# A change to a kernel

A Trainium2 kernel in raw Bass. Each change is traced through the code before it is run; then its result is given, and at the end why.

## The inputs

From the reference program:

~~~python
D_MODEL = 1024
BATCH = 1
SEQ = 512
DEPTH = 1
DEC_BATCH = 8
DEC_SEQ = 16
PAST_LEN = 128
CHUNK = 64
Q_BLOCK = 128
N_MIXERS = 2
SB_HEADS = 16
SB_HEAD_DIM = D_MODEL // SB_HEADS
RW_HEAD_DIM = 64
RW_HEADS = D_MODEL // RW_HEAD_DIM
DECAY_LORA = 64
AAA_LORA = 64
GATE_LORA = 160
N_EXPERTS = 16
N_GROUPS = 4
EXPERTS_PER_GROUP = N_EXPERTS // N_GROUPS
TOP_K = 2
D_EXPERT = 512
NORM_EPS = 1e-6
LNX_EPS = 64e-5
kernel_name = 'hybrid_stickbreak_rwkv7_grouped_moe_stream_step'
_drawn_inputs = setup_inputs
def setup_inputs(seed: int = 0) -> dict:
    key = jax.random.key(seed)
    ks = iter(jax.random.split(key, 48))
    f32 = jnp.float32
    nrm = lambda shape, scale: jax.random.normal(next(ks), shape, f32) * scale
    D = D_MODEL
    return {
        'x_prompt': nrm((BATCH, SEQ, D), 1.0),
        'x_sample': nrm((DEC_BATCH, DEC_SEQ, D), 1.0),
        'cache_sb_k': nrm((DEC_BATCH, PAST_LEN, SB_HEADS, SB_HEAD_DIM), 1.0),
        'cache_sb_v': nrm((DEC_BATCH, PAST_LEN, SB_HEADS, SB_HEAD_DIM), 1.0),
        'state_rw_wkv': nrm((DEC_BATCH, RW_HEADS, RW_HEAD_DIM, RW_HEAD_DIM), 0.5),
        'state_rw_shift': nrm((DEC_BATCH, 1, D), 1.0),
        'c_prompt': nrm((BATCH, D), 1.0),
        'c_sample': nrm((DEC_BATCH, D), 1.0),
        'ada_w': nrm((DEPTH, D, 6 * D), 0.5 * D ** -0.5),
        'ada_b': nrm((DEPTH, 6 * D), 0.02),
        'norm_mix_g': 1.0 + nrm((DEPTH, D), 0.02),
        'norm_ffn_g': 1.0 + nrm((DEPTH, D), 0.02),
        'final_norm_g': 1.0 + nrm((D,), 0.02),
        'sb_w_qkv': nrm((D, 3 * D), D ** -0.5),
        'sb_w_o': nrm((D, D), D ** -0.5),
        'rw_mu': jax.random.uniform(next(ks), (6, D), f32, 0.0, 1.0),
        'rw_w_r': nrm((D, D), D ** -0.5),
        'rw_w_k': nrm((D, D), D ** -0.5),
        'rw_w_v': nrm((D, D), D ** -0.5),
        'rw_w0': jax.random.uniform(next(ks), (D,), f32, -5.0, 0.0),
        'rw_w1': nrm((D, DECAY_LORA), D ** -0.5),
        'rw_w2': nrm((DECAY_LORA, D), 0.5 * DECAY_LORA ** -0.5),
        'rw_a0': nrm((D,), 0.3),
        'rw_a1': nrm((D, AAA_LORA), D ** -0.5),
        'rw_a2': nrm((AAA_LORA, D), 0.5 * AAA_LORA ** -0.5),
        'rw_g1': nrm((D, GATE_LORA), D ** -0.5),
        'rw_g2': nrm((GATE_LORA, D), GATE_LORA ** -0.5),
        'rw_k_k': 0.85 + nrm((D,), 0.02),
        'rw_k_a': 1.0 + nrm((D,), 0.02),
        'rw_r_k': nrm((RW_HEADS, RW_HEAD_DIM), 0.1),
        'rw_lnx_g': 1.0 + nrm((D,), 0.02),
        'rw_lnx_b': nrm((D,), 0.02),
        'rw_w_o': nrm((D, D), D ** -0.5),
        'router_w': nrm((D, N_EXPERTS), D ** -0.5),
        'router_bias': nrm((N_EXPERTS,), 0.01),
        'exp_w_gate': nrm((DEPTH, N_EXPERTS, D, D_EXPERT), D ** -0.5),
        'exp_w_up': nrm((DEPTH, N_EXPERTS, D, D_EXPERT), D ** -0.5),
        'exp_w_down': nrm((DEPTH, N_EXPERTS, D_EXPERT, D), D_EXPERT ** -0.5),
    }
def setup_inputs(seed=0):
    import zlib
    import numpy as np
    out = dict(_drawn_inputs(seed))
    spreads = {}
    factors = {'norm_mix_g': 3.01, 'final_norm_g': 2.883}
    for name, (base, spread) in spreads.items():
        noise = np.random.default_rng([zlib.crc32(name.encode()), seed]).standard_normal(out[name].shape)
        drawn = base * np.exp(spread * noise) if base else spread * noise
        out[name] = __import__('jax').numpy.asarray(drawn.astype(out[name].dtype))
    for name, factor in factors.items():
        out[name] = (out[name] * factor).astype(out[name].dtype)
    return out
~~~

## The kernel

This version passes the check below. Parts that the changes do not touch are left out, as marked.

~~~python
from contextlib import ExitStack
import concourse.bass as bass
from concourse import mybir
F32 = mybir.dt.float32
I32 = mybir.dt.int32
BF16 = mybir.dt.bfloat16
F32R = mybir.dt.float32r
ALU = mybir.AluOpType
ACT = mybir.ActivationFunctionType
AX_X = mybir.AxisListType.X
P = 128
D = 1024
KD = D // P
SEQ = 512
NS = 8
SS = 16
NSAM = NS * SS
PAST = 128
TOK = SEQ + NSAM
NT = TOK // P
NTP = SEQ // P
NC = 1 + NS
H = 16
HD = 64
NPAIR = H // 2
CW = 32
NG4 = P // CW
ADW = 512
BIAS_ROW = CW - 1
NE = 16
NGRP = 4
EPG = NE // NGRP
FE = 512
KF = FE // P
EPS = 1e-6
SCALE = HD ** -0.5
def stream_step(nc, io):
    with ExitStack() as ctx:
        build(nc, io, ctx)
def build(nc, io, ctx):
    def sb(name, shape, dt=F32, c=ctx):
        return c.enter_context(nc.sbuf_tensor(name, shape, dt))
    def next_place():
        return -(-nc.sbuf_base // 32) * 32
    def sem(name):
        return ctx.enter_context(nc.semaphore(name))
    x_tok = sb("x_tok", [P, NT, D])
    h_T_at = next_place()
    h_T = sb("h_T", [P, KD, TOK])
    ident = sb("ident", [P, P])
# ... lines 51 to 59 left out
    zero_a = sb("zero_a", [P, 1])
    phase_a = ExitStack()
    o_T_at = next_place()
    o_T = sb("o_T", [P, NPAIR, TOK], c=phase_a)
    mod_rows = sb("mod_rows", [P, 8, ADW], c=phase_a)
    ada_w_at = next_place()
    ada_w = sb("ada_w", [P, 3, KD, ADW], c=phase_a)
    w_pair_at = next_place()
    w_pair = sb("w_pair", [P, 3, KD, P], c=phase_a)
    wp_lo = nc.alloc_sbuf_tensor_at("wp_lo", [P, 3, KD, P], F32R, offset=w_pair_at, align_bytes=32)
    wp_hi = nc.alloc_sbuf_tensor_at("wp_hi", [P, 3, KD, P], F32R, offset=ada_w_at + 4 * KD * ADW, align_bytes=32)
    o_lo = nc.alloc_sbuf_tensor_at("o_lo", [P, NPAIR, TOK], F32R, offset=o_T_at, align_bytes=32)
    o_hi = nc.alloc_sbuf_tensor_at("o_hi", [P, NPAIR, TOK], F32R, offset=w_pair_at, align_bytes=32)
    wo_lo = nc.alloc_sbuf_tensor_at("wo_lo", [P, NPAIR, D], F32R, offset=ada_w_at + 4 * KD * ADW, align_bytes=32)
    wo_hi = nc.alloc_sbuf_tensor_at("wo_hi", [P, NPAIR, D // 2], F32R, offset=ada_w_at, align_bytes=32)
    h_lo = nc.alloc_sbuf_tensor_at("h_lo", [P, KD, TOK], F32R, offset=h_T_at, align_bytes=32)
    h_hi = nc.alloc_sbuf_tensor_at("h_hi", [P, KD, TOK], F32R, offset=ada_w_at + 4 * KD * (ADW + 3 * P), align_bytes=32)
    past_k = sb("past_k", [P, NS, P], c=phase_a)
    past_v = sb("past_v", [P, NS, P], c=phase_a)
    past_kT = sb("past_kT", [P, NS, P], c=phase_a)
    q_z = sb("q_z", [P, 2, TOK], c=phase_a)
    k_T = sb("k_T", [P, TOK], c=phase_a)
    v_T_at = next_place()
    v_T = sb("v_T", [P, SEQ], c=phase_a)
    qkv_s = sb("qkv_s", [P, 3, P], c=phase_a)
    k_tok = sb("k_tok", [P, NT, P], c=phase_a)
    v_tok = sb("v_tok", [P, NT, P], c=phase_a)
    ntri_at = next_place()
    ntri = sb("ntri", [P, P], c=phase_a)
    ntri_r = nc.alloc_sbuf_tensor_at("ntri_r", [P, P], F32R, offset=ntri_at, align_bytes=32)
    nones = sb("nones", [P, P], c=phase_a)
    zeros = sb("zeros", [P, D // 2], c=phase_a)
    c_T = sb("c_T", [P, KD, CW], c=phase_a)
    ZC = 6 * 512
    ZH = ZC // 2
    ew_at = next_place()
    ew_t = sb("ew_t", [P, ZC], c=phase_a)
    ew_sp = sb("ew_sp", [P, ZC], c=phase_a)
    ew_w = sb("ew_w", [P, ZC], c=phase_a)
    sp_hi = nc.alloc_sbuf_tensor_at("sp_hi", [P, ZC], F32R, offset=ew_at, align_bytes=32)
    sp_lo = nc.alloc_sbuf_tensor_at("sp_lo", [P, ZC], F32R, offset=ew_at + 8 * ZC, align_bytes=32)
    sp_sums = nc.alloc_sbuf_tensor_at("sp_sums", [P, 6 * P], F32, offset=v_T_at, align_bytes=32)
    ada_w3 = nc.alloc_sbuf_tensor_at("ada_w3", [P, KD, ADW], F32, offset=ew_at + 4 * (ZC + 2 * D), align_bytes=32)
    c_rows = mod_rows[:, 6:8, :].rearrange("p a n -> p (a n)")
    c_tmp = mod_rows[:, 4:6, :].rearrange("p a n -> p (a n)")
    in_rows = v_T[0:64, 0:P]
    xs = [ew_t[:, 0:1024], ew_t[:, 1024:2048], ew_t[:, 2048:3072], ew_sp[:, 0:1024], ew_sp[:, 1024:2048]]
    x_sq = o_T[:, :, :].rearrange("p k n -> p (k n)")[:, 0:D]
    w_o = ada_w[:, 1:3, :, :].rearrange("p a k n -> p (a k n)").rearrange("p (k n) -> p k n", n=D)
    phase_a.close()
    MAX_SLOTS = NE + 2 * TOK // P - 1
    exp_w = sb("exp_w", [P, 2, 3 * 4096])
    gate2 = sb("gate2", [P, 2, D])
    std2 = sb("std2", [P, NT])
    ones_b = sb("ones_b", [P, P], BF16)
    before_b = sb("before_b", [P, P], BF16)
    chosen_b = sb("chosen_b", [P, NT, NE], BF16)
    router_w = sb("router_w", [P, KD, CW])
    expert_sel = sb("expert_sel", [P, NE])
    logits_T = sb("logits_T", [P, P])
# ... lines 120 to 142 left out
    TAB_E, TAB_N = 0, MAX_SLOTS + 1
    TAB_F = TAB_N + 1
    TAB_G = TAB_F + MAX_SLOTS + 1
    TAB_W = TAB_G + MAX_SLOTS + 1
    TAB_L = TAB_W + MAX_SLOTS + 1
    TAB = TAB_L + 1
# ... lines 149 to 166 left out
    RING = 4
    UK = KD // RING
    w_lo = sb("w_lo", [P, RING, UK * FE], F32R)
    gate_diag = sb("gate_diag", [P, NT, 2, P])
    w_hi = nc.alloc_sbuf_tensor_at("w_hi", [P, RING, UK * FE], F32R, offset=h_T_at, align_bytes=32)
    y_rows = exp_w[:, 0, 0:NT * 2 * D].rearrange("p (t r n) -> p t r n", r=2, n=D)
    g_fin = exp_w[:, 1, 4096:4096 + D]
    g_ffn = tmp
    ZIN = -(-(MAX_SLOTS + 1) // (NPAIR - 1))
    ZOUT = -(-(MAX_SLOTS - NE - 1) // (NPAIR - 1))
    slots_in = nc.dram_tensor("slots_in", [ZIN * (NPAIR - 1) * P, D], F32, kind="Internal").ap()
    slots_out = nc.dram_tensor("slots_out", [(NE + 1 + ZOUT * (NPAIR - 1)) * P, D], F32, kind="Internal").ap()
    slots_in_z = slots_in.rearrange("(p n) (a c) -> p (n a) c", p=P, a=2)
    slots_out_z = slots_out[NE * P:, :].rearrange("(p n) (a c) -> p (n a) c", p=P, a=2)
    def zero_rows(n):
        return zeros[:, :].unsqueeze(1).to_broadcast([P, 2 * n, D // 2])
    z = ctx.enter_context(nc.psum_tensor("z", [P, ZC], F32))
    fill_ps = ctx.enter_context(nc.psum_tensor("fill_ps", [P, 2, 512], F32))
    def zb(b, a=0, e=512):
        return z[:, 512 * b + a:512 * b + e]
    def blocks_of(buf, first, step, n):
        lo = first - first % step
        return buf[:, lo:lo + step * n].rearrange("p (n c) -> p n c", c=step)[:, :, first % step:first % step + P]
# ... lines 190 to 226 left out
    wp_hi_ready = sem("wp_hi_ready")
    wp_lo_ready = sem("wp_lo_ready")
    modT_ready = sem("modT_ready")
    mod_T_mm = sem("mod_T_mm")
    ada_mm = sem("ada_mm")
    ada_kept = sem("ada_kept")
    z_ready = sem("z_ready")
    fill_ready = sem("fill_ready")
    fill_kept = sem("fill_kept")
    abs_ready = sem("abs_ready")
    exp_ready = sem("exp_ready")
    ln_ready = sem("ln_ready")
    sp_ready = sem("sp_ready")
    sp_masked = sem("sp_masked")
    keep_sum = sem("keep_sum")
    sp_hi_ready = sem("sp_hi_ready")
    sp_lo_ready = sem("sp_lo_ready")
    sums_ready = sem("sums_ready")
    tri_ready = sem("tri_ready")
    logw_ready = sem("logw_ready")
    w_ready = sem("w_ready")
    w_masked = sem("w_masked")
    o_ready = sem("o_ready")
    o_kept = sem("o_kept")
    rows_loaded = sem("rows_loaded")
    exp_loaded = [sem(f"{c}_loaded") for c in ("gate", "up", "down")]
    x_slot_loaded = sem("x_slot_loaded")
    y_slot_stored = sem("y_slot_stored")
    zeros_stored = sem("zeros_stored")
    consts_b = sem("consts_b")
    scattered = sem("scattered")
    gathered = [sem(f"gathered{t}") for t in range(NT)]
    bias_loaded = sem("bias_loaded")
    rows_mm = sem("rows_mm")
    rows_kept = sem("rows_kept")
    o_hi_ready = sem("o_hi_ready")
    o_lo_ready = sem("o_lo_ready")
# ... lines 264 to 302 left out
    def phase_b_sync(sp):
# ... lines 304 to 328 left out
        with sp.Fori(0, n) as j:
# ... lines 330 to 332 left out
            def fetch_over(i):
                sp.wait_ge(exp_loaded[i], 16 * (j + 2))
                sp.nop(nofuse=True)
                load_expert(sp, i, fetch, fetch % 2, then != after)
            sp.wait_ge(lo_ready, (2 * RING) * j + RING)
# ... lines 338 to 347 left out
        for i in range(3):
            sp.wait_ge(exp_loaded[i], 16 * (n + 2))
        sp.nop(nofuse=True)
        sp.dma_start(g_fin, io["final_norm_g"].unsqueeze(0).to_broadcast([P, D])).then_inc(rows_loaded, 16)
        for t in range(NT):
            sp.wait_ge(y_ready, t + 1)
            dst = yp_v[:, t, :] if t < NTP else ys_v
            sp.dma_start(dst, y_rows[:, t, 0, :]).then_inc(y_stored, 16)
        sp.wait_ge(y_stored, 16 * NT)
    def load_expert(sp, i, e, b, cond):
        more = {} if cond is None else {"cond": cond}
        dst = exp_w[:, bass.ds(b, 1), i * 4096:(i + 1) * 4096].rearrange("p b (k f) -> p b k f", f=(FE, FE, D)[i])
        src = io[("exp_w_gate", "exp_w_up", "exp_w_down")[i]][0].rearrange("e (k p) f -> p e k f", p=P)
        sp.dma_start(dst, src[:, bass.ds(e, 1)], **more).then_inc(exp_loaded[i], 16)
    def raw_unit(b, u):
        return exp_w[:, bass.ds(b, 1), u * UK * FE:(u + 1) * UK * FE]
    def hi_unit(act, b, u):
        act.activation(w_hi[:, u % RING, :].unsqueeze(1), raw_unit(b, u), ACT.Copy).then_inc(hi_ready, 1)
    def lo_unit(dve, b, u):
        dve.tensor_tensor(w_lo[:, u % RING, :].unsqueeze(1), raw_unit(b, u), w_hi[:, u % RING, :].bitcast(F32).unsqueeze(1),
                          ALU.subtract).then_inc(lo_ready, 1)
    def slot_expert(eng, j):
        return eng.value_load(slot_tab[0:1, bass.ds(j, 1)], min_val=0, max_val=NE - 1)
    def slot_fetched(eng, j):
        return eng.value_load(slot_tab[0:1, bass.ds(j + TAB_W, 1)], min_val=16, max_val=16 * (MAX_SLOTS + 2))
    def phase_b_pool(pool):
# ... lines 374 to 397 left out
        for r, slots in ((0, before_last), (1, n)):
            pool.wait_ge(y_slot_stored, slots * 16 + 16)
            pool.nop(nofuse=True)
            for t in range(NT):
                pool.indirect_dma_start(out=y_rows[:, t, r, :], out_offset=None, in_=slots_out[:, :],
                                        in_offset=bass.IndirectOffsetOnAxis(ap=row_i[:, t, r:r + 1], axis=0)
                                        ).then_inc(gathered[t] if r else first_gathered, 16)
    def rms(act, src, dst, done, count):
        act.activation(sq_tmp[:, :], src, ACT.Square, accum_out=dst).then_inc(sq_ready, 1)
        act.wait_ge(sq_ready, count)
        act.activation(dst, dst, ACT.Sqrt, scale=1.0 / D, bias=eps1[:, 0:1]).then_inc(done, 1)
    def phase_b_act(act):
        for k in range(NPAIR):
            if k < NPAIR - 1:
                act.wait_ge(wo_used, k + 1)
            else:
                act.wait_ge(proj_ready, NT)
            act.activation(wo_hi[:, k, :], w_o[:, k, D // 2:D], ACT.Copy).then_inc(wo_hi_ready, 1)
        for t in range(NT + 3):
            if t < NT:
                act.wait_ge(proj_added, NT + t + 1)
                rms(act, x_tok[:, t, :], std2[:, t:t + 1], std2_ready, NT + t + 1)
            if t >= 3:
                u = t - 3
                act.wait_ge(route_mm, u + 1)
                if u:
                    act.wait_ge(logits_ready, u)
                act.activation(logits_T[:, :], fill_ps[:, 1, 0:P], ACT.Copy).then_inc(route_kept, 1)
        act.activation(zero_a[:, :], eps1[:, :], ACT.Exp).then_inc(table_set, 1)
        act.wait_ge(logits_ready, NT)
# ... lines 428 to 436 left out
        act.wait_ge(table_set, 2)
        act.activation(zero_a[:, :], eps1[:, :], ACT.Copy).then_inc(y_slot_kept, 1)
        act.wait_ge(y_slot_kept, 1)
        with act.Fori(0, n) as j:
# ... lines 441 to 447 left out
            act.wait_ge(unit_used, (2 * RING) * j + RING)
            act.activation(sig[:, :], zb(0), ACT.Sigmoid).then_inc(gate_sig, 1)
            b = slot_expert(act, j + 1) % 2
            act.wait_ge(exp_loaded[0], slot_fetched(act, j + 1))
# ... lines 452 to 455 left out
            act.wait_ge(y_slot_stored, 16 * (j + 1))
            act.activation(y_slot[:, :], z[:, 1024:2048], ACT.Copy).then_inc(y_slot_kept, 1)
        for t in range(NT):
            if t:
# ... lines 460 to 463 left out
    def rest_of_wo(dve, c, k):
        cols = slice(c * D // 2, (c + 1) * D // 2)
        dve.wait_ge(wo_hi_ready, c * NPAIR + k + 1)
        dve.tensor_tensor(wo_lo[:, k, cols], w_o[:, k, cols], wo_hi[:, k, :].bitcast(F32),
                          ALU.subtract).then_inc(wo_lo_ready, 1)
    def keep_rows(dve, rs):
        for r in rs:
            kind, part = r // 2, r % 2
            dve.wait_ge(rows_mm, r + 1)
            if kind == 2:
                dve.wait_ge(rows_loaded, 48)
                dve.scalar_tensor_tensor(out=scale2[:, part, :], in0=pair_ps(r), scalar=1.0, in1=g_ffn[:, :],
                                         op0=ALU.add, op1=ALU.mult).then_inc(rows_kept, 1)
            else:
                dst = {0: gate1, 1: shift2, 3: gate2}[kind]
                dve.tensor_copy(dst[:, part, :], pair_ps(r)).then_inc(rows_kept, 1)
    def add_projected(dve, q):
        c, t = divmod(q, NT)
        cols = slice(c * D // 2, (c + 1) * D // 2)
        dve.wait_ge(proj_ready, q + 1)
        if q == 0:
            dve.wait_ge(rows_kept, 6)
        else:
            dve.wait_ge(proj_added, q)
        dve.tensor_tensor(tmp[:, cols], zb(q % 4), gate1[:, t // NTP, cols], ALU.mult).then_inc(proj_kept, 1)
        dve.wait_ge(proj_kept, q + 1)
        dve.tensor_tensor(x_tok[:, t, cols], x_tok[:, t, cols], tmp[:, cols], ALU.add).then_inc(proj_added, 1)
    def phase_b_dve(dve):
        n_step = [0]
        def step(ins):
            n_step[0] += 1
            ins.then_inc(route_step, 1)
            dve.wait_ge(route_step, n_step[0])
# ... lines 497 to 526 left out
        def ranks(v, n, out):
            for j in range(EPG):
                for lo, hi, op in ((0, j, ALU.is_gt), (j + 1, EPG, ALU.is_ge)):
                    if hi > lo:
                        ins = dve.tensor_tensor(cmp4[:, 0:n, lo:hi, j], v[:, :, j:j + 1].to_broadcast([P, n, hi - lo]),
                                                v[:, :, lo:hi], op)
            step(ins)
            step(dve.tensor_reduce(out, cmp4[:, 0:n], AX_X, ALU.add))
# ... lines 535 to 585 left out
        for r, src in ((0, sel), (1, rows)):
# ... lines 587 to 591 left out
        def keep_slotT(j):
            dve.wait_ge(x_slotT_mm, j + 1)
            rows_T = z[:, 2048:3072].rearrange("p (k c) -> p k c", c=P)
            dve.tensor_copy(x_slotT_hi[:, :, :], rows_T).then_inc(x_hi_ready, 1)
            dve.wait_ge(x_hi_ready, j + 1)
            dve.tensor_tensor(x_slotT_lo[:, :, :], rows_T, x_slotT_hi[:, :, :].bitcast(F32),
                              ALU.subtract).then_inc(x_slotT_kept, 1)
        for t in range(NT):
            for r in range(2):
# ... lines 601 to 608 left out
        with dve.Fori(0, n) as j:
# ... lines 610 to 613 left out
            dve.wait_ge(gate_sig, j + 1)
            dve.tensor_tensor(sig[:, :], sig[:, :], zb(0), ALU.mult).then_inc(sig_step, 1)
            dve.wait_ge(sig_step, j + 1)
            dve.wait_ge(unit_used, (2 * RING) * (j + 1))
            for a in range(2):
                cols = slice(a * FE // 2, (a + 1) * FE // 2)
                dve.tensor_tensor(hid[:, cols], sig[:, cols], zb(1)[:, cols], ALU.mult).then_inc(hid_ready, 1)
            for a in range(2):
                dve.wait_ge(hidT_mm, 2 * j + a + 1)
# ... lines 623 to 643 left out
    def pair_ps(r):
        b = 2 * (r % 3) if r < 6 else 2 * (7 - r)
        return z[:, 512 * b:512 * b + 1024]
    def mix_ps(t):
        return z[:, 1024 * (t % 3):1024 * (t % 3) + 1024]
    def phase_b_pe(pe):
        def acc(out, lhsT, rhs, start=False, stop=False):
            return pe.matmul(out, lhsT, rhs, start=start, stop=stop, skip_group_check=True)
        def spread(r):
            kind, part = r // 2, r % 2
            for c in range(2):
                mm = acc(pair_ps(r)[:, 512 * c:512 * c + 512], sel_tok[:, part, :], mod_rows[:, 2 * kind + c, :],
                         start=True, stop=True)
            mm.then_inc(rows_mm, 1)
# ... lines 658 to 681 left out
        def turn_h2(u):
            pe.wait_ge(h2_ready, u + 1)
            if u:
                pe.wait_ge(h2T_kept, u)
            else:
                pe.wait_ge(rows_kept, 6)
            for k in range(KD):
                mm = pe.transpose(z[:, 2048 + k * P:2048 + (k + 1) * P], h2_tok[:, u, k * P:(k + 1) * P], ident[:, :])
            mm.then_inc(h2T_mm, 1)
        def route(u):
            pe.wait_ge(h2T_kept, u + 1)
            if u:
                pe.wait_ge(route_kept, u)
            for k in range(KD):
                g = k % NG4
                mm = acc(fill_ps[CW * g:CW * g + CW, 1, 0:P], router_w[:, k, :],
                         h_T[:, k, u * P:(u + 1) * P], start=(k < NG4), stop=(k >= NG4))
            mm.then_inc(route_mm, 1)
        def sum_route(u):
            pe.wait_ge(route_kept, u + 1)
            acc(fill_ps[:, 0, NE * u:NE * (u + 1)], logits_T[:, :], expert_sel[:, :],
                start=(u == 0), stop=True).then_inc(logits_ready, 1)
        for q in range(NT):
            project_out(q)
# ... lines 706 to 725 left out
        def turn_slot(ks):
            for k in ks:
                mm = pe.transpose(z[:, 2048 + k * P:2048 + (k + 1) * P], x_slot[:, k * P:(k + 1) * P], ident[:, :])
            return mm
# ... lines 730 to 771 left out
        def mix(t, r):
            for c in range(2):
                cols = slice(512 * c, 512 * c + 512)
                mm = acc(mix_ps(t)[:, cols], gate_diag[:, t, r, :], y_rows[:, t, r, cols], start=(r == 0), stop=(r == 1))
            return mm
# ... lines 777 to 784 left out
    FILLS = 9
    block = ctx.enter_context(nc.Block())
    @block.sync
    def _(sp):
# ... lines 789 to 797 left out
        def load_pair(p, first):
            if not first:
                sp.wait_ge(fill_ready, (p - 1) * FILLS + 4)
            for c in range(3):
                sp.dma_start(w_pair[:, c], qkv_v[:, :, bass.ds(p * P + c * D, P)]).then_inc(wqkv_loaded[c], 16)
            if not first:
                sp.wait_ge(fill_ready, (p - 1) * FILLS + 6)
            sp.dma_start(past_k[:, :, :], ck_v[:, :, bass.ds(p * P, P)]).then_inc(past_k_loaded, 16)
        def store_pair(p):
            sp.wait_ge(fill_kept, (p + 1) * FILLS)
            c = bass.ds(p * P, P)
            sp.dma_start(kp_v[:, :, c], k_tok[:, 0:NTP, :]).then_inc(kv_stored, 16)
            sp.dma_start(vp_v[:, :, c], v_tok[:, 0:NTP, :]).then_inc(kv_stored, 16)
            sp.dma_start(ks_v[:, c], k_tok[:, NTP, :]).then_inc(kv_stored, 16)
            sp.dma_start(vs_v[:, c], v_tok[:, NTP, :]).then_inc(kv_stored, 16)
        load_pair(0, True)
        sp.dma_start(past_v[:, :, :], cv_v[:, :, 0:P]).then_inc(past_v_loaded, 16)
        sp.wait_ge(ada_mm, 1)
# ... lines 816 to 818 left out
        def serve_pair(p, more):
            sp.dma_start(slots_in_z[:, bass.ds(p * 2 * ZIN, 2 * ZIN), :], zero_rows(ZIN)).then_inc(zeros_stored, 16)
            sp.dma_start(slots_out_z[:, bass.ds(p * 2 * ZOUT + 2, 2 * ZOUT), :], zero_rows(ZOUT)).then_inc(zeros_stored, 16)
            store_pair(p)
            if more:
                load_pair(p + 2, False)
            sp.wait_ge(o_ready, p + 1)
            sp.dma_start(past_v[:, :, :], cv_v[:, :, bass.ds((p + 1) * P, P)]).then_inc(past_v_loaded, 16)
            sp.wait_ge(ada_mm, p + 5)
            sp.dma_start(ada_w[:, 0], ada_v[:, :, bass.ds((p + 5) * ADW, ADW)]).then_inc(ada_loaded[0], 16)
        with sp.Fori(0, NPAIR - 2) as p:
            serve_pair(p, True)
        serve_pair(NPAIR - 2, False)
        sp.wait_ge(fill_ready, NPAIR * FILLS)
# ... lines 833 to 836 left out
    def _(pool):
# ... lines 838 to 840 left out
        pool.memset(ntri[:, :], -1.0).then_inc(consts_set, 1)
        pool.memset(nones[:, :], -1.0).then_inc(consts_set, 1)
        pool.memset(eps1[:, :], EPS).then_inc(consts_set, 1)
        pool.memset(zeros[:, :], 0.0).then_inc(consts_set, 1)
# ... lines 845 to 863 left out
        def causal(buf, half):
            for first, step, n in (((0, 512, 3), (1408, 512, 1)), ((1536, 384, 2), (2048, 256, 2), (2560, 128, 2)))[half]:
                v = buf[:, first:first + P] if n == 1 else blocks_of(buf, first, step, n)
                last = pool.affine_select(out=v, in_=v, compare_op=ALU.is_gt, fill=0.0, base=0,
                                          pattern=[[0, n], [1, P]] if n > 1 else [[1, P]], channel_multiplier=-1)
            return last
        def mask(buf, ready, done, p):
            pool.wait_ge(ready, 2 * p + 1)
            pool.nop(nofuse=True)
            causal(buf, 0).then_inc(done, 1)
            pool.wait_ge(ready, 2 * p + 2)
            pool.nop(nofuse=True)
            causal(buf, 1).then_inc(done, 1)
            pool.wait_ge(done, 3 * p + 2)
            pool.nop(nofuse=True)
            v = buf[:, 2560:2816].rearrange("p (a s q) -> p a s q", a=2, s=NS)
            pool.affine_select(out=v, in_=v, compare_op=ALU.is_ge, fill=0.0, base=0,
                               pattern=[[0, 2], [-SS, NS], [0, SS]], channel_multiplier=1).then_inc(done, 1)
        with pool.Fori(0, NPAIR) as p:
            mask(ew_sp, sp_ready, sp_masked, p)
            mask(ew_w, w_ready, w_masked, p)
        phase_b_pool(pool)
    @block.scalar
    def _(act):
# ... lines 888 to 895 left out
        for t in range(NT):
            act.wait_ge(rstd_ready, 1)
            act.activation(xs[t], x_tok[:, t, :], ACT.Copy, scale=rstd[:, t:t + 1]).then_inc(xs_ready, 1)
        def split_w(p, cs=range(3)):
            for c in cs:
                act.wait_ge(wqkv_loaded[c], 16 * (p + 1))
                act.activation(wp_hi[:, c], w_pair[:, c], ACT.Copy).then_inc(wp_hi_ready, 1)
        act.wait_ge(ada_mm, 3)
        split_w(0, [0])
        for k in range(KD):
            act.wait_ge(hT_ready, k + 1)
            act.activation(h_hi[:, k, 0:SEQ], h_T[:, k, 0:SEQ], ACT.Copy).then_inc(h_hi_ready, 1)
        split_w(0, [1, 2])
        act.wait_ge(hT_ready, KD + 2 * KD)
        act.activation(h_hi[:, :, SEQ:TOK], h_T[:, :, SEQ:TOK], ACT.Copy).then_inc(h_hi_ready, 1)
        split_w(1)
        def attend(p, split, last=False):
            halves = (slice(0, ZH), slice(ZH, ZC))
            for i, a in enumerate(halves):
                act.wait_ge(abs_ready, 2 * p + i + 1)
                act.activation(ew_t[:, a], ew_t[:, a], ACT.Exp, scale=-1.0).then_inc(exp_ready, 1)
            for i, a in enumerate(halves):
                act.wait_ge(exp_ready, 2 * p + i + 1)
                act.activation(ew_t[:, a], ew_t[:, a], ACT.Ln, bias=1.0).then_inc(ln_ready, 1)
            for i, a in enumerate(halves):
                act.wait_ge(sp_masked, 3 * p + (1, 3)[i])
                act.activation(sp_hi[:, a], ew_sp[:, a], ACT.Copy).then_inc(sp_hi_ready, 1)
            if last:
                act.wait_ge(fill_ready, NPAIR * FILLS)
                act.wait_ge(o_kept, NPAIR - 1)
                for k in range(NPAIR - 2):
                    act.activation(o_hi[:, k, :], o_T[:, k, :], ACT.Copy).then_inc(o_hi_ready, 1)
            act.wait_ge(logw_ready, p + 1)
            for a in halves:
                act.activation(ew_w[:, a], z[:, a], ACT.Exp).then_inc(w_ready, 1)
            if last:
                act.wait_ge(wo_loaded, 16)
                act.wait_ge(ada_mm, 4 + NPAIR)
                for k in range(NPAIR):
                    act.activation(wo_hi[:, k, :], w_o[:, k, 0:D // 2], ACT.Copy).then_inc(wo_hi_ready, 1)
            act.wait_ge(o_ready, p + 1)
            act.activation(o_T[:, bass.ds(p, 1), 0:SEQ], zb(0).unsqueeze(1), ACT.Copy)
            act.activation(o_T[:, bass.ds(p, 1), SEQ:TOK], zb(1, 0, P).unsqueeze(1), ACT.Copy).then_inc(o_kept, 1)
            if split:
                split_w(p + 2)
            if last:
                for k in (NPAIR - 2, NPAIR - 1):
                    act.wait_ge(o_kept, k + 2)
                    act.activation(o_hi[:, k, :], o_T[:, k, :], ACT.Copy).then_inc(o_hi_ready, 1)
        with act.Fori(0, NPAIR - 2) as p:
            attend(p, True)
        attend(NPAIR - 2, False)
        attend(NPAIR - 1, False, last=True)
        phase_b_act(act)
    @block.vector
    def _(dve):
        dve.wait_ge(silu_sig, 1)
        dve.tensor_tensor(c_rows[0:NC, :], c_rows[0:NC, :], c_tmp[0:NC, :], ALU.mult).then_inc(silu_ready, 1)
        dve.wait_ge(setup_T, 1)
        dve.wait_ge(consts_set, 9)
        dve.tensor_copy(c_T[:, :, 0:NC], fill_ps[:, 0, 0:KD * NC].rearrange("p (k c) -> p k c", c=NC)).then_inc(setup_T_used, 1)
        dve.tensor_copy(ada_bT[:, :], fill_ps[:, 0, 128:128 + 6 * KD]).then_inc(setup_T_used, 1)
        dve.tensor_copy(norm_gT[:, :], fill_ps[:, 0, 128 + 6 * KD:128 + 8 * KD]).then_inc(setup_T_used, 1)
        dve.wait_ge(consts_set, 11)
        dve.tensor_copy(ntri_r[:, :], ntri[:, :]).then_inc(tri_ready, 1)
        dve.wait_ge(std_ready, 1)
        dve.reciprocal(rstd[:, :], rstd[:, :]).then_inc(rstd_ready, 1)
        for j in range(4):
            dve.wait_ge(ada_mm, j + 1)
            dve.tensor_copy(mod_rows[:, j, :], fill_ps[:, 1, :]).then_inc(ada_kept, 1)
        dve.wait_ge(mod_T_mm, 1)
        dve.tensor_tensor(mod_T[:, :, :], fill_ps[:, 0, 0:2 * KD * NC].rearrange("p (k c) -> p k c", c=NC),
                          ada_bT[:, 0:2 * KD].unsqueeze(2).to_broadcast([P, 2 * KD, NC]), ALU.add).then_inc(small_dve, 1)
        dve.wait_ge(small_dve, 1)
        dve.scalar_tensor_tensor(out=scale_T[:, :, :], in0=mod_T[:, KD:2 * KD, :], scalar=1.0,
                                 in1=norm_gT[:, 0:KD].unsqueeze(2).to_broadcast([P, KD, NC]),
                                 op0=ALU.add, op1=ALU.mult).then_inc(modT_ready, 1)
        dve.wait_ge(modT_ready, 1)
        def split_w(p, cs=range(3)):
            for c in cs:
                dve.wait_ge(wp_hi_ready, 3 * p + c + 1)
                dve.tensor_tensor(wp_lo[:, c], w_pair[:, c], wp_hi[:, c].bitcast(F32), ALU.subtract).then_inc(wp_lo_ready, 1)
        for k in range(KD + 1):
            if k < KD:
                dve.wait_ge(xsT_ready, k + 1)
                dve.tensor_scalar(h_T[:, k, 0:SEQ], zb(k % 6), scale_T[:, k, 0:1], mod_T[:, k, 0:1],
                                  ALU.mult, ALU.add).then_inc(hT_ready, 1)
            if k == 1:
                split_w(0, [0])
            if k >= 1:
                dve.wait_ge(h_hi_ready, k)
                dve.tensor_tensor(h_lo[:, k - 1, 0:SEQ], h_T[:, k - 1, 0:SEQ], h_hi[:, k - 1, 0:SEQ].bitcast(F32),
                                  ALU.subtract).then_inc(h_lo_ready, 1)
        split_w(0, [1, 2])
        def keep(p, f):
            dve.wait_ge(fill_ready, p * FILLS + f + 1)
            src = fill_ps[:, f % 2, :]
            blocks = src.rearrange("p (s k) -> p s k", k=P)
            if f == 0:
                dve.tensor_scalar(q_z[0:HD, 0, 0:SEQ], src[0:HD, :], SCALE, None, ALU.mult)
                ins = dve.tensor_scalar(q_z[HD:P, 1, 0:SEQ], src[HD:P, :], SCALE, None, ALU.mult)
            elif f == 1:
                ins = dve.tensor_copy(k_T[:, 0:SEQ], src)
            elif f == 2:
                ins = dve.tensor_copy(v_T[:, :], src)
            elif f == 3:
                ins = dve.tensor_copy(qkv_s[:, :, :], blocks[:, 0:3])
# ... lines 1003 to 1008 left out
            elif f == 8:
                dve.tensor_copy(k_tok[:, NTP, :], qkv_s[:, 1, :])
                dve.tensor_copy(v_tok[:, NTP, :], qkv_s[:, 2, :])
                dve.tensor_scalar(q_z[0:HD, 0, SEQ:TOK], src[0:HD, 0:P], SCALE, None, ALU.mult)
                dve.tensor_scalar(q_z[HD:P, 1, SEQ:TOK], src[HD:P, 0:P], SCALE, None, ALU.mult)
                ins = dve.tensor_copy(k_T[:, SEQ:TOK], src[:, P:2 * P])
            ins.then_inc(fill_kept, 1)
        keep(0, 0)
        for a in range(2):
# ... lines 1018 to 1020 left out
            for k in range(4 * a, 4 * a + 4):
                hv = h_T[:, k, SEQ:TOK].rearrange("p (s q) -> p s q", q=SS)
                src = zb(2 + a, 128 * (k % 4), 128 * (k % 4) + 128).rearrange("p (s q) -> p s q", q=SS)
                dve.tensor_tensor(hv, src, scale_T[:, k, 1:NC].unsqueeze(2).to_broadcast([P, NS, SS]),
                                  ALU.mult).then_inc(hT_ready, 1)
        for k in range(KD):
            hv = h_T[:, k, SEQ:TOK].rearrange("p (s q) -> p s q", q=SS)
            dve.wait_ge(hT_ready, KD + k + 1)
            dve.tensor_tensor(hv, hv, mod_T[:, k, 1:NC].unsqueeze(2).to_broadcast([P, NS, SS]),
                              ALU.add).then_inc(hT_ready, 1)
        dve.wait_ge(h_hi_ready, KD + 1)
        dve.tensor_tensor(h_lo[:, :, SEQ:TOK], h_T[:, :, SEQ:TOK], h_hi[:, :, SEQ:TOK].bitcast(F32),
                          ALU.subtract).then_inc(h_lo_ready, 1)
        def keep_slice(p):
            dve.wait_ge(ada_mm, p + 5)
            dve.tensor_copy(mod_rows[:, bass.ds(p, 1), :], fill_ps[:, 1, :].unsqueeze(1)).then_inc(ada_kept, 1)
        def rest_of_o(k):
            dve.wait_ge(o_hi_ready, k + 1)
            dve.tensor_tensor(o_lo[:, k, :], o_T[:, k, :], o_hi[:, k, :].bitcast(F32), ALU.subtract).then_inc(o_lo_ready, 1)
        last_q = sp_sums[:, 0:2 * P].rearrange("p (h c) -> p h c", h=2)
        two_q = sp_sums[:, 2 * P:6 * P].rearrange("p (h c) -> p h c", h=2)
        def attend(p, more, split):
            halves = (slice(0, ZH), slice(ZH, ZC))
            for i, a in enumerate(halves):
                dve.wait_ge(z_ready, 2 * p + i + 1)
                dve.tensor_scalar(ew_t[:, a].bitcast(I32), z[:, a].bitcast(I32), 0x7FFFFFFF, None,
                                  ALU.bitwise_and).then_inc(abs_ready, 1)
            if more:
                keep(p + 1, 0)
            else:
                keep_slice(p)
            for i, a in enumerate(halves):
                dve.wait_ge(ln_ready, 2 * p + i + 1)
                dve.scalar_tensor_tensor(out=ew_sp[:, a], in0=z[:, a], scalar=0.0, in1=ew_t[:, a],
                                         op0=ALU.max, op1=ALU.add).then_inc(sp_ready, 1)
            if more:
                keep(p + 1, 1)
            dve.wait_ge(sp_hi_ready, 2 * p + 1)
            dve.tensor_tensor(sp_lo[:, halves[0]], ew_sp[:, halves[0]], sp_hi[:, halves[0]].bitcast(F32),
                              ALU.subtract).then_inc(sp_lo_ready, 1)
            dve.wait_ge(sp_masked, 3 * p + 3)
            dve.tensor_tensor(last_q, blocks_of(ew_sp, 2048 + P, 256, 2), blocks_of(ew_sp, 1408, 512, 2),
                              ALU.add).then_inc(sums_ready, 1)
            dve.tensor_tensor(two_q[:, :, 0:P], blocks_of(ew_sp, 1024 + P, 512, 2), blocks_of(ew_sp, 2048, 256, 2),
                              ALU.add).then_inc(sums_ready, 1)
            dve.wait_ge(sums_ready, 3 * p + 1)
            dve.tensor_tensor(two_q[:, :, P:2 * P], blocks_of(ew_sp, 1024 + 2 * P, 512, 2), last_q,
                              ALU.add).then_inc(sums_ready, 1)
            dve.wait_ge(sp_hi_ready, 2 * p + 2)
            dve.tensor_tensor(sp_lo[:, halves[1]], ew_sp[:, halves[1]], sp_hi[:, halves[1]].bitcast(F32),
                              ALU.subtract).then_inc(sp_lo_ready, 1)
            if more:
                dve.wait_ge(logw_ready, p + 1)
                for f in range(2, 6):
                    keep(p + 1, f)
            if not more:
                for k in range(NPAIR - 2):
                    rest_of_o(k)
                for k in range(NPAIR):
                    rest_of_wo(dve, 0, k)
            if more:
                dve.wait_ge(kv_stored, 64 * (p + 1))
                dve.wait_ge(o_ready, p + 1)
                for f in range(6, 9):
                    keep(p + 1, f)
                keep_slice(p)
            else:
                for k in (NPAIR - 2, NPAIR - 1):
                    rest_of_o(k)
            if split:
                split_w(p + 2)
# ... lines 1092 to 1095 left out
        with dve.Fori(0, NPAIR - 2) as p:
            attend(p, True, True)
        attend(NPAIR - 2, True, False)
        attend(NPAIR - 1, False, False)
        phase_b_dve(dve)
    @block.tensor
    def _(pe):
        def ada_slice(src, out):
            for k in range(KD):
                g = k % NG4
                mm = pe.matmul(out[CW * g:CW * g + CW, :], c_T[:, k, :], src[:, k, :],
                               start=(k < NG4), stop=(k >= NG4), skip_group_check=True)
            return mm
        def transposes(srcs, out):
            for i, s in enumerate(srcs):
                mm = pe.transpose(out[:, i * P:(i + 1) * P], s, ident[:, :])
            return mm
# ... lines 1113 to 1118 left out
        def slice_by_channel(j):
            pe.wait_ge(ada_kept, j + 1)
            for k in range(4 * j, 4 * j + 4):
                mm = pe.matmul(fill_ps[:, 0, k * NC:(k + 1) * NC], mod_rows[:, j, (k % 4) * P:(k % 4 + 1) * P],
                               sum_sel[:, :], start=(k == 0), stop=True, skip_group_check=True)
            return mm
        pe.wait_ge(setup_T_used, 3)
        for j in range(4):
# ... lines 1127 to 1132 left out
            if j in (1, 2):
                pe.wait_ge(xs_ready, NT)
                for k in range(3 * j - 3, 3 * j):
                    transposes([xs[t][:, k * P:(k + 1) * P] for t in range(NTP)], zb(k)).then_inc(xsT_ready, 1)
        slice_by_channel(3).then_inc(mod_T_mm, 1)
        for k in (6, 7):
            pe.wait_ge(hT_ready, k - 5)
            transposes([xs[t][:, k * P:(k + 1) * P] for t in range(NTP)], zb(k % 6)).then_inc(xsT_ready, 1)
        def project(p, f, first=False):
            out = fill_ps[:, f % 2, :]
# ... lines 1143 to 1168 left out
            elif f < 8:
                src = (k_T, v_T)[f - 6]
                mm = transposes([src[:, t * P:(t + 1) * P] for t in range(NTP)], out)
            else:
                mm = transposes([qkv_s[:, 0, :], qkv_s[:, 1, :]], out)
            mm.then_inc(fill_ready, 1)
        def acc(out, lhsT, rhs, start=False, stop=False):
            return pe.matmul(out, lhsT, rhs, start=start, stop=stop, skip_group_check=True)
        def acc(out, lhsT, rhs, start=False, stop=False):
            return pe.matmul(out, lhsT, rhs, start=start, stop=stop, skip_group_check=True)
        def scores(p):
            pe.wait_ge(fill_kept, (p + 1) * FILLS)
            pe.wait_ge(o_kept, p + 1)
            def late(h):
                acc(zb(2 + h, 0, 384), k_T[:, P:2 * P], q_z[:, h, P:SEQ], start=True)
                return acc(zb(2 + h, 384, 512), k_T[:, 3 * P:4 * P], q_z[:, h, 3 * P:SEQ])
            for h in range(2):
                acc(zb(h), k_T[:, 0:P], q_z[:, h, 0:SEQ], start=True)
            late(0).then_inc(z_ready, 1)
            late(1)
            acc(zb(4), k_T[:, 2 * P:3 * P], q_z[:, :, 2 * P:SEQ], start=True)
            acc(zb(5, 0, 256), k_T[:, SEQ:TOK], q_z[:, :, SEQ:TOK], start=True)
            past = zb(5, 256, 512).rearrange("p (h s q) -> p h s q", h=2, s=NS)
            for s in range(NS):
                mm = acc(past[:, :, s, :], past_kT[:, s, :], q_z[:, :, SEQ + SS * s:SEQ + SS * (s + 1)])
            mm.then_inc(z_ready, 1)
        def keep_sums(p):
            pe.wait_ge(tri_ready, 1)
            for b in range(6):
                if b % 3 == 0:
                    pe.wait_ge(sp_lo_ready, 2 * p + 1 + b // 3)
                acc(zb(b), ntri_r[:, :], sp_hi[:, 512 * b:512 * b + 512])
                acc(zb(b), ntri_r[:, :], sp_lo[:, 512 * b:512 * b + 512])
            pe.wait_ge(sums_ready, 3 * p + 3)
            for h in range(2):
                k1, k2, k3 = 1024 + 512 * h, 2048 + 256 * h, 1408 + 512 * h
                for dst, src in ((512 * h + 128, ew_sp[:, k1:k1 + P]), (512 * h + 256, sp_sums[:, 2 * P * (h + 1):2 * P * (h + 2)]),
                                 (k1 + 128, ew_sp[:, k2:k2 + P]), (k1 + 256, sp_sums[:, P * h:P * (h + 1)]),
                                 (k2 + 128, ew_sp[:, k3:k3 + P])):
                    acc(z[:, dst:dst + src.shape[1]], nones[:, :], src)
            acc(zb(5, 256, 512), nones[:, :], ew_sp[:, 2560:2816], stop=True).then_inc(logw_ready, 1)
        def values(p):
            pe.wait_ge(w_masked, 3 * p + 3)
            pe.wait_ge(past_v_loaded, 16 * (p + 1))
            for kb in range(NTP):
                for h in range(2):
                    src = (512 * h, 1024 + 512 * h, 2048 + 256 * h, 1408 + 512 * h)[kb]
                    n = SEQ - kb * P
                    acc(z[HD * h:HD * h + HD, kb * P:SEQ], v_tok[:, kb, HD * h:HD * h + HD],
                        ew_w[:, src:src + n], start=(kb == 0))
            for h in range(2):
                acc(z[HD * h:HD * h + HD, 512:640], v_tok[:, NTP, HD * h:HD * h + HD],
                    ew_w[:, 2560 + P * h:2688 + P * h], start=True)
            for s in range(NS):
                for h in range(2):
                    c = 2816 + P * h + SS * s
                    mm = acc(z[HD * h:HD * h + HD, 512 + SS * s:512 + SS * (s + 1)],
                             past_v[:, s, HD * h:HD * h + HD], ew_w[:, c:c + SS])
            mm.then_inc(o_ready, 1)
        def attend(p, more):
            def modulate():
                pe.wait_ge(ada_loaded[0], 16 * (p + 2))
                ada_slice(ada_w[:, 0], fill_ps[:, 1, :]).then_inc(ada_mm, 1)
            scores(p)
            if more:
                for f in range(3):
                    project(p + 1, f)
            else:
                pe.wait_ge(ada_kept, p + 4)
                modulate()
            keep_sums(p)
            if more:
                for f in range(3, 6):
                    project(p + 1, f)
            values(p)
            if more:
                for f in range(6, 9):
                    project(p + 1, f)
            if more:
                pe.wait_ge(fill_kept, (p + 1) * FILLS + 8)
                modulate()
        project(0, 0, first=True)
        for a in range(2):
            pe.wait_ge(hT_ready, 3 + a)
            transposes([xs[NTP][:, k * P:(k + 1) * P] for k in range(4 * a, 4 * a + 4)],
                       zb(2 + a)).then_inc(xsT_ready, 1)
        for f in range(1, FILLS):
            project(0, f, first=True)
        with pe.Fori(0, NPAIR - 1) as p:
            attend(p, True)
        attend(NPAIR - 1, False)
        phase_b_pe(pe)
_INS = ["x_prompt", "x_sample", "cache_sb_k", "cache_sb_v", "c_prompt", "c_sample", "ada_w", "ada_b",
        "norm_mix_g", "norm_ffn_g", "final_norm_g", "sb_w_qkv", "sb_w_o", "router_w", "router_bias",
        "exp_w_gate", "exp_w_up", "exp_w_down"]
_OUTS = {"y_prompt": (1, SEQ, D), "y_sample": (NS, SS, D), "k_prompt": (1, SEQ, H, HD), "v_prompt": (1, SEQ, H, HD),
         "k_sample": (NS, SS, H, HD), "v_sample": (NS, SS, H, HD)}
def kernel(**inputs):
# ... lines 1267 to 1271 left out
    for name in _INS:
        a = _np.ascontiguousarray(inputs[name])
        arrays[f"in_{name}"] = a
        io[name] = nc.dram_tensor(f"in_{name}", a.shape, mybir.dt.from_np(a.dtype), kind="ExternalInput").ap()
    for name, shape in _OUTS.items():
        io[name] = nc.dram_tensor(f"out_{name}", shape, F32, kind="ExternalOutput").ap()
# ... lines 1278 to 1282 left out
~~~

## The check

Each version is built for the chip and then run in the instruction-level simulator with its race detector on. The run must end, and the outputs must be finite and agree with the reference within bounds. A version can fail by a data race, a semaphore race, a deadlock, NaN or inf, wrong values, a read of memory that it has not written, or a refusal by the build. The simulator fills memory that was never written with NaN and refuses most reads of bytes that still belong to an earlier tile.

## Change 1, to the kernel above

~~~diff
--- before.py
+++ after.py
@@ -76,18 +76,22 @@
     h_hi = nc.alloc_sbuf_tensor_at("h_hi", [P, KD, TOK], F32R, offset=ada_w_at + 4 * KD * (ADW + 3 * P), align_bytes=32)
     past_k = sb("past_k", [P, NS, P], c=phase_a)
     past_v = sb("past_v", [P, NS, P], c=phase_a)
+    past_kT_at = next_place()
     past_kT = sb("past_kT", [P, NS, P], c=phase_a)
     q_z = sb("q_z", [P, 2, TOK], c=phase_a)
     k_T = sb("k_T", [P, TOK], c=phase_a)
     v_T_at = next_place()
     v_T = sb("v_T", [P, SEQ], c=phase_a)
     qkv_s = sb("qkv_s", [P, 3, P], c=phase_a)
+    sb("sums_end", [P, P], c=phase_a)
     k_tok = sb("k_tok", [P, NT, P], c=phase_a)
     v_tok = sb("v_tok", [P, NT, P], c=phase_a)
     ntri_at = next_place()
     ntri = sb("ntri", [P, P], c=phase_a)
     ntri_r = nc.alloc_sbuf_tensor_at("ntri_r", [P, P], F32R, offset=ntri_at, align_bytes=32)
+    nones_at = next_place()
     nones = sb("nones", [P, P], c=phase_a)
+    nones_r = nc.alloc_sbuf_tensor_at("nones_r", [P, P], F32R, offset=nones_at, align_bytes=32)
     zeros = sb("zeros", [P, D // 2], c=phase_a)
     c_T = sb("c_T", [P, KD, CW], c=phase_a)
     ZC = 6 * 512
@@ -98,7 +102,9 @@
     ew_w = sb("ew_w", [P, ZC], c=phase_a)
     sp_hi = nc.alloc_sbuf_tensor_at("sp_hi", [P, ZC], F32R, offset=ew_at, align_bytes=32)
     sp_lo = nc.alloc_sbuf_tensor_at("sp_lo", [P, ZC], F32R, offset=ew_at + 8 * ZC, align_bytes=32)
-    sp_sums = nc.alloc_sbuf_tensor_at("sp_sums", [P, 6 * P], F32, offset=v_T_at, align_bytes=32)
+    sp_sums = nc.alloc_sbuf_tensor_at("sp_sums", [P, 2, 4 * P], F32, offset=v_T_at, align_bytes=32)
+    sums_lo = nc.alloc_sbuf_tensor_at("sums_lo", [P, 2, 4 * P], F32R, offset=v_T_at, align_bytes=32)
+    sums_hi = nc.alloc_sbuf_tensor_at("sums_hi", [P, 2, 4 * P], F32R, offset=past_kT_at, align_bytes=32)
     ada_w3 = nc.alloc_sbuf_tensor_at("ada_w3", [P, KD, ADW], F32, offset=ew_at + 4 * (ZC + 2 * D), align_bytes=32)
     c_rows = mod_rows[:, 6:8, :].rearrange("p a n -> p (a n)")
     c_tmp = mod_rows[:, 4:6, :].rearrange("p a n -> p (a n)")
@@ -242,6 +248,8 @@
     sp_hi_ready = sem("sp_hi_ready")
     sp_lo_ready = sem("sp_lo_ready")
     sums_ready = sem("sums_ready")
+    sums_hi_ready = sem("sums_hi_ready")
+    sums_lo_ready = sem("sums_lo_ready")
     tri_ready = sem("tri_ready")
     logw_ready = sem("logw_ready")
     w_ready = sem("w_ready")
@@ -920,6 +928,9 @@
             for i, a in enumerate(halves):
                 act.wait_ge(sp_masked, 3 * p + (1, 3)[i])
                 act.activation(sp_hi[:, a], ew_sp[:, a], ACT.Copy).then_inc(sp_hi_ready, 1)
+            act.activation(sums_hi[:, :, 0:P], blocks_of(ew_sp, 2048, 256, 2), ACT.Copy).then_inc(sums_hi_ready, 1)
+            act.wait_ge(sums_ready, 3 * p + 3)
+            act.activation(sums_hi[:, :, P:4 * P], sp_sums[:, :, P:4 * P], ACT.Copy).then_inc(sums_hi_ready, 1)
             if last:
                 act.wait_ge(fill_ready, NPAIR * FILLS)
                 act.wait_ge(o_kept, NPAIR - 1)
@@ -958,6 +969,7 @@
         dve.tensor_copy(norm_gT[:, :], fill_ps[:, 0, 128 + 6 * KD:128 + 8 * KD]).then_inc(setup_T_used, 1)
         dve.wait_ge(consts_set, 11)
         dve.tensor_copy(ntri_r[:, :], ntri[:, :]).then_inc(tri_ready, 1)
+        dve.tensor_copy(nones_r[:, :], nones[:, :]).then_inc(tri_ready, 1)
         dve.wait_ge(std_ready, 1)
         dve.reciprocal(rstd[:, :], rstd[:, :]).then_inc(rstd_ready, 1)
         for j in range(4):
@@ -1037,8 +1049,8 @@
         def rest_of_o(k):
             dve.wait_ge(o_hi_ready, k + 1)
             dve.tensor_tensor(o_lo[:, k, :], o_T[:, k, :], o_hi[:, k, :].bitcast(F32), ALU.subtract).then_inc(o_lo_ready, 1)
-        last_q = sp_sums[:, 0:2 * P].rearrange("p (h c) -> p h c", h=2)
-        two_q = sp_sums[:, 2 * P:6 * P].rearrange("p (h c) -> p h c", h=2)
+        last_q = sp_sums[:, :, P:2 * P]
+        two_q = sp_sums[:, :, 2 * P:4 * P]
         def attend(p, more, split):
             halves = (slice(0, ZH), slice(ZH, ZC))
             for i, a in enumerate(halves):
@@ -1069,6 +1081,12 @@
             dve.wait_ge(sp_hi_ready, 2 * p + 2)
             dve.tensor_tensor(sp_lo[:, halves[1]], ew_sp[:, halves[1]], sp_hi[:, halves[1]].bitcast(F32),
                               ALU.subtract).then_inc(sp_lo_ready, 1)
+            dve.wait_ge(sums_hi_ready, 2 * p + 1)
+            dve.tensor_tensor(sums_lo[:, :, 0:P], blocks_of(ew_sp, 2048, 256, 2), sums_hi[:, :, 0:P].bitcast(F32),
+                              ALU.subtract).then_inc(sums_lo_ready, 1)
+            dve.wait_ge(sums_hi_ready, 2 * p + 2)
+            dve.tensor_tensor(sums_lo[:, :, P:4 * P], sp_sums[:, :, P:4 * P], sums_hi[:, :, P:4 * P].bitcast(F32),
+                              ALU.subtract).then_inc(sums_lo_ready, 1)
             if more:
                 dve.wait_ge(logw_ready, p + 1)
                 for f in range(2, 6):
@@ -1193,20 +1211,23 @@
                 mm = acc(past[:, :, s, :], past_kT[:, s, :], q_z[:, :, SEQ + SS * s:SEQ + SS * (s + 1)])
             mm.then_inc(z_ready, 1)
         def keep_sums(p):
-            pe.wait_ge(tri_ready, 1)
+            pe.wait_ge(tri_ready, 2)
             for b in range(6):
                 if b % 3 == 0:
                     pe.wait_ge(sp_lo_ready, 2 * p + 1 + b // 3)
                 acc(zb(b), ntri_r[:, :], sp_hi[:, 512 * b:512 * b + 512])
                 acc(zb(b), ntri_r[:, :], sp_lo[:, 512 * b:512 * b + 512])
-            pe.wait_ge(sums_ready, 3 * p + 3)
+            for sp in (sp_hi, sp_lo):
+                acc(blocks_of(z, 2048 + P, 256, 2), nones_r[:, :], blocks_of(sp, 1408, 512, 2))
+                acc(zb(5, 256, 512), nones_r[:, :], sp[:, 2560:2816])
             for h in range(2):
-                k1, k2, k3 = 1024 + 512 * h, 2048 + 256 * h, 1408 + 512 * h
-                for dst, src in ((512 * h + 128, ew_sp[:, k1:k1 + P]), (512 * h + 256, sp_sums[:, 2 * P * (h + 1):2 * P * (h + 2)]),
-                                 (k1 + 128, ew_sp[:, k2:k2 + P]), (k1 + 256, sp_sums[:, P * h:P * (h + 1)]),
-                                 (k2 + 128, ew_sp[:, k3:k3 + P])):
-                    acc(z[:, dst:dst + src.shape[1]], nones[:, :], src)
-            acc(zb(5, 256, 512), nones[:, :], ew_sp[:, 2560:2816], stop=True).then_inc(logw_ready, 1)
+                acc(zb(h, P, 2 * P), nones[:, :], ew_sp[:, 1024 + 512 * h:1024 + 512 * h + P])
+            pe.wait_ge(sums_lo_ready, 2 * p + 2)
+            for h in range(2):
+                for sums in (sums_hi, sums_lo):
+                    acc(zb(h, 2 * P, 4 * P), nones_r[:, :], sums[:, h, 2 * P:4 * P])
+                    mm = acc(zb(2 + h, P, 3 * P), nones_r[:, :], sums[:, h, 0:2 * P], stop=(h == 1))
+            mm.then_inc(logw_ready, 1)
         def values(p):
             pe.wait_ge(w_masked, 3 * p + 3)
             pe.wait_ge(past_v_loaded, 16 * (p + 1))
~~~

### Trace

1. The diff, hunk by hunk.
- Allocation: `past_kT_at` and `nones_at` are recorded, `sums_end` [P, P] follows `qkv_s`, and `nones_r` (F32R) aliases `nones`.
- `sp_sums` becomes [P, 2, 512] at `v_T_at`. `sums_lo` (F32R) has the same address, and `sums_hi` (F32R) sits at `past_kT_at`.
- New semaphores: `sums_hi_ready`, `sums_lo_ready`.
- ACT `attend`: two copies into `sums_hi`, with `sums_ready >= 3p+3` before the second.
- DVE setup: `nones_r <- nones`, a second increment of `tri_ready`.
- `last_q` and `two_q` are re-sliced from `sp_sums`.
- DVE `attend`: two subtractions into `sums_lo`.
- PE `keep_sums`: waits `tri_ready >= 2` and `sums_lo_ready >= 2p+2`, drops the `sums_ready` wait, and has new matmuls into banks 0 to 5.

2. Bytes per partition, counted from `v_T_at`. `v_T` is 0..2047, `qkv_s` 2048..3583, `sums_end` 3584..4095, and `k_tok` starts at 4096. `sp_sums` is 2·512·4 = 4096 bytes, so it stops short of `k_tok`. Head 0 is 0..2047. Head 1 is 2048..4095: block 0 over `qkv_s[:,0]`, `last_q` over `qkv_s[:,1]`, `two_q` over `qkv_s[:,2]` and `sums_end`. The old tensor ended at 3071, so `qkv_s[:,2]` is newly covered. `sums_hi` is 4096 bytes and `past_kT` is 8·128·4 = 4096, an exact fit. Growth is 512 bytes.

3. Arithmetic, old terms against new, for head h with k1 = 1024+512h, k2 = 2048+256h, k3 = 1408+512h.
- 512h+128 ← `ew_sp[k1:k1+P]`: kept as `zb(h, P, 2P)` with `nones`.
- 512h+256, width 256 ← `two_q[h]`: now `sums[:, h, 2P:4P]`, hi plus lo.
- k1+128 ← `ew_sp[k2:k2+P]` and k1+256 ← `last_q[h]`: now `zb(2+h, P, 3P)` ← `sums[:, h, 0:2P]`. Block 0 comes from `blocks_of(ew_sp, 2048, 256, 2)` = columns 2048 and 2304 = k2, block 1 is `last_q`.
- k2+128 ← k3: `blocks_of(z, 2176, 256, 2)` gives 2176 and 2432, both in bank 4. `blocks_of(sp, 1408, 512, 2)` has lo = 1024 and offset 384, giving 1408 and 1920 = k3.
- Bank 5 columns 256..511 ← `sp[:, 2560:2816]`, hi plus lo.

All six terms survive. None has `start`, and `scores` set the written-bits of these columns.

4. Are `sp_hi` and `sp_lo` complete for the new PE reads? Column 1408 is in half 0; 1920 and 2560 are in half 1. The loop waits `sp_lo_ready >= 2p+1` at b=0 and `2p+2` at b=3, before the new matmuls. The `ew_sp` read with `nones` is covered too: `sp_lo_ready 2p+2` follows `sp_hi_ready 2p+2`, which follows `sp_masked 3p+3`. The removed `sums_ready` wait is replaced by `sums_lo_ready 2p+2` ← `sums_hi_ready 2p+2` ← `sums_ready 3p+3`.

5. Counts. `sums_hi_ready` gains 2 per trip from ACT only: waits 1,2 at p=0, 7,8 at p=3, 15,16 at p=7. `sums_lo_ready` gains 2 per trip from DVE only, and PE waits 2, 8, 16. `tri_ready` reaches 2 from two DVE copies. Each semaphore has one incrementing engine.

Is there a cycle? DVE's three sums need `sp_hi_ready 2p+1` and `sp_masked 3p+3`; ACT passes both before its `sums_ready` wait. DVE then waits on `sums_hi_ready`, which needs nothing later from DVE. PE's fills 0..2 precede `keep_sums`, and DVE keeps 0 and 1 earlier in the trip. No instruction waits on its own successor.

6. `sums_hi` over `past_kT`. PE reads `past_kT` in `scores(p)`, whose last matmul gives `z_ready 2p+2`. The Trainium skill (PSUM — Partial Sum Buffer) states that matmuls start and complete in program order. ACT's write follows `sp_masked 3p+3` ← `sp_ready 2p+2` ← `ln_ready` ← `exp_ready` ← `abs_ready 2p+2` ← `z_ready 2p+2`, so it comes after that read. The writer of `past_kT` for p+1 is in the lines of `keep` left out (f = 4..7). By `load_pair`'s `fill_ready ... + 6` and the printed f=6,7 projections, it belongs to keeps 2..5 or later, all behind `dve.wait_ge(logw_ready, p + 1)`. That increment rides on the last matmul that reads `sums_hi`. DVE's own reads of `sums_hi` precede `sums_lo_ready 2p+2`, hence `logw_ready`. The previous trip's PE reads end before `logw_ready p`, which ACT waited for.

7. `sp_sums` and `sums_lo` over `v_T` and `qkv_s`. Writers for p+1 are `keep(p+1, 2)` and `keep(p+1, 3)`, behind `logw_ready p+1`, so all sum readers have finished. Readers from the trip before are PE's projections 7 and 8 and the DVE copies `k_tok[:, NTP, :] <- qkv_s[:, 1, :]` and `v_tok[:, NTP, :] <- qkv_s[:, 2, :]` in `keep(p, 8)`. Can the `two_q` write overtake the read of `qkv_s[:,2]`? That copy has no increment of its own, but the last copy of f=8 increments `fill_kept`, the DVE queue is strict FIFO, and `scores(p)` waits `fill_kept >= (p+1)·9`. The chain then runs `z_ready` to `sp_masked 3p+3`, which DVE waits for before the sums. `qkv_s[:,1]` already lay under the old `two_q` through the same chain. Projections 6..8 precede `scores` on PE.

8. The in-place subtraction. `sums_lo[:, :, P:4P]` overwrites `sp_sums[:, :, P:4P]` with an identical pattern. ACT's read has completed (`sums_hi_ready 2p+2`). DVE's read of `last_q` in the third sum completed at `sums_ready 3p+3`, which lies upstream of that wait. `sums_lo[:, :, 0:P]` is disjoint from `last_q` and `two_q`. Every column read by PE is written under the name `sums_hi` or `sums_lo` on each trip, and `sp_sums[:, :, 0:P]` is never read. `sums_end` is never accessed by its own name.

9. The first ACT copy has no new wait. It reads `ew_sp` at 2048 and 2304 behind `act.wait_ge(sp_masked, 3 * p + 3)`. Its neighbour `sp_hi[:, a]` writes other bytes. The next write of `ew_sp` is in trip p+1, behind `ln_ready`, later on ACT and downstream of `logw_ready`. The six `o_hi` copies of the last trip still wait `fill_ready` and `o_kept`.

10. `nones_r`. Is the memset finished at the copy? `nones` is the increment directly after `ntri`'s, and DVE waits `consts_set >= 11`. Lines 838 to 840 hold at most three earlier increments, so both memsets are within the first five. One question remains: the bytes are last written as `nones_r`, yet `acc(zb(h, P, 2 * P), nones[:, :], ...)` reads them as F32 `nones`. The name `nones` was written by the memset, the value −1.0 is unchanged by the copy, and `tri_ready >= 2` orders the read. A similar re-read exists where `o_T` blocks share bytes with `o_lo`, though not on the same element after the overwrite. Whether the build objects to this mixed read, the Trainium skill does not say.

11. Operands. The F32R matmuls pair `nones_r` with F32R moving operands. Outputs are 256 columns inside one bank on all 128 partitions. A two-block moving operand and a strided PSUM output appear in `scores`, in F32. The Trainium skill (SBUF — State Buffer) allows later dimensions that step within a partition, as these do. Each F32R operand is produced by ACT or DVE under its F32R name. The hi plus lo split carries the value as the `ntri_r` path does.

12. Weighing. No ordering fault, count mismatch or lost term was found. The riskiest new access is ACT's write of `sums_hi` over `past_kT`, closed on one side by `act.wait_ge(sp_masked, 3 * p + (1, 3)[i])` and on the other by `dve.wait_ge(logw_ready, p + 1)`. What remains possible is a complaint about reading `nones` after the `nones_r` write, or a refusal of the blocked F32R matmul; neither follows from the printed lines. The version should pass.

Verdict before the run: it passes the check (chance of passing: 72 in 100).

### Result

The version read memory that it had not written, or went out of bounds.

~~~text
RuntimeError: Attempt to read data for sbuf tensor nones (id: 43) accessed memory that's potentially conflicting with
  - nones_r_58 (line 94, 
~~~

## Trying a fix

Step 10 raised this mixed read. The message, cut after `line 94`, names `nones` as read and `nones_r` (allocated there) as conflicting: `acc(zb(h, P, 2 * P), nones[:, :], ...)` follows the `nones_r` write. The repair must read those bytes through `nones_r`.

~~~diff
--- before.py
+++ after.py
@@ -1222,5 +1222,5 @@
                 acc(zb(5, 256, 512), nones_r[:, :], sp[:, 2560:2816])
             for h in range(2):
-                acc(zb(h, P, 2 * P), nones[:, :], ew_sp[:, 1024 + 512 * h:1024 + 512 * h + P])
+                acc(zb(h, P, 2 * P), nones_r[:, :].bitcast(F32), ew_sp[:, 1024 + 512 * h:1024 + 512 * h + P])
             pe.wait_ge(sums_lo_ready, 2 * p + 2)
             for h in range(2):
~~~

The F32 matmul now reads the tensor that last wrote the bytes, through the same `bitcast(F32)` view that the subtractions use. The value stays -1.0, `tri_ready >= 2` still orders the read, and no count or space changes. The remaining risks are a bitcast stationary operand, unused so far in the printed code, and a hidden fault in the blocked F32R matmuls or the `sums_hi` overlay. Both look smaller than the fault cured. Chance of passing: 85 in 100.

The patched version passed the check.

The run confirms that reading the bytes through `nones_r` removes the refusal, and that the bitcast stationary operand is accepted; a chip was not run. The patch only quiets the check: address, dtype, the value -1.0 and ordering stay as before, and nothing is given up. "The repair must read those bytes through `nones_r`" is too strict: separate storage for `nones_r` would also do. No other printed matmul reads `nones`.

## Why change 1 failed

The rule comes from the message and the check's description: bytes belong to the tensor that wrote them last, and most reads under another name are refused whatever the ordering. Before the change no printed line placed another tensor at the address of `nones` within this phase, and no printed line reads `ntri` after its copy, since PE uses `ntri_r`. By the code, the read is ordered behind the copy of -1.0 onto itself, so only the checker objects; a chip was not run.

The trace in hindsight. Step 10 found the access but let it go because "The name `nones` was written by the memset". It assumed that an earlier write under a name keeps it readable after an alias overwrites the bytes, and treated the matter as a build question. The check's stated refusal concerns ownership in the simulator. The printed `ntri`/`ntri_r` pair showed the pattern: PE reads only the new name. Step 12 ranked this as merely possible and wrote that it does not "follow from the printed lines". The read does follow the alias write on every schedule, because PE waits for `tri_ready >= 2`.

Step 10's memset count is also unsupported: three omitted lines do not bound the increments, since they may hold a loop. Step 12's doubt about "a refusal of the blocked F32R matmul" was no fault: the patched version keeps that matmul. Step 6 says that the `logw_ready` increment "rides on the last matmul that reads `sums_hi`"; it rides on the last matmul of all, which reads `sums_lo`, and the `sums_hi` reads complete before it in program order, so the step's conclusion stands.

To carry over. When a change places an alias over a tensor and writes through it, list every later read of those bytes and check that each uses the name that wrote last, with `bitcast` where the dtype differs. Correct ordering and an unchanged value do not satisfy the simulator's check.
